# The turn of the modulation rows into per-channel shift and scale columns, through PSUM transposes

A Trainium2 kernel in Tile, reviewed for correctness before it was run.

## The reference

~~~python
import jax
import jax.numpy as jnp
from jax import lax
import numpy as np
D_MODEL = 1024
BATCH = 1
SEQ = 512
DEPTH = 1
CTX_LEN = 256
GRID_W = 64
CHUNK = 64
EPS = 1e-6
RET_HEADS = 4
RET_DK = 256
RET_DV = 512
RET_QK = RET_HEADS * RET_DK
RET_V = RET_HEADS * RET_DV
ROPE_THETA = 10000.0
ROPE_FREQS = RET_DK // 4
SSD_INNER = 2 * D_MODEL
SSD_HEADDIM = 64
SSD_HEADS = SSD_INNER // SSD_HEADDIM
SSD_GROUPS = 8
SSD_HPG = SSD_HEADS // SSD_GROUPS
SSD_STATE = 128
SSD_BC = SSD_GROUPS * SSD_STATE
SSD_CONV_W = 5
SSD_CONV_DIM = SSD_INNER + 2 * SSD_BC
SSD_NORM_GROUP = SSD_INNER // SSD_GROUPS
N_BRANCH = 2
IN_SIZES = (RET_QK, RET_QK, RET_V, RET_V, SSD_INNER, SSD_CONV_DIM, 2 * SSD_HEADS, N_BRANCH * D_MODEL)
IN_OFFSETS = tuple(int(o) for o in np.cumsum(IN_SIZES)[:-1])
IN_DIM = int(sum(IN_SIZES))
kernel_name = 'hybrid_retention_ssd_dit_layer'
def rmsnorm(x, w):
    xf = x.astype(jnp.float32)
    return xf * lax.rsqrt(jnp.mean(xf * xf, axis=-1, keepdims=True) + EPS) * w.astype(jnp.float32)
def grid_rope_tables(n_tokens):
    rows = n_tokens // GRID_W
    row = jnp.repeat(jnp.arange(rows, dtype=jnp.float32), GRID_W)
    col = jnp.tile(jnp.arange(GRID_W, dtype=jnp.float32), rows)
    inv_freq = ROPE_THETA ** (-jnp.arange(ROPE_FREQS, dtype=jnp.float32) / ROPE_FREQS)
    ang = jnp.stack([row[:, None] * inv_freq, col[:, None] * inv_freq], axis=1)
    return jnp.cos(ang), jnp.sin(ang)
def apply_grid_rope(x, cos, sin):
    b, L, h, d = x.shape
    xb = x.reshape(b, L, h, 2, 2, ROPE_FREQS)
    x1, x2 = xb[..., 0, :], xb[..., 1, :]
    cs, sn = cos[None, :, None], sin[None, :, None]
    return jnp.stack([x1 * cs - x2 * sn, x1 * sn + x2 * cs], axis=-2).reshape(b, L, h, d)
def dwconv_centred(x, w, bias):
    ch = x.shape[-1]
    y = lax.conv_general_dilated(x, w[:, None, :].astype(x.dtype), (1,),
                                 [(SSD_CONV_W // 2, SSD_CONV_W // 2)],
                                 dimension_numbers=('NWC', 'WIO', 'NWC'), feature_group_count=ch)
    return y + bias
def chunk_scan(q, k, v, log_a, s0, include_diag):
    f32 = jnp.float32
    b, L, g, n = q.shape
    r, p = v.shape[-2:]
    nc = L // CHUNK
    qc = q.astype(f32).reshape(b, nc, CHUNK, g, n)
    kc = k.astype(f32).reshape(b, nc, CHUNK, g, n)
    vc = v.astype(f32).reshape(b, nc, CHUNK, g, r, p)
    acum = jnp.cumsum(log_a.astype(f32).reshape(b, nc, CHUNK, g, r), axis=2)
    idx = jnp.arange(CHUNK)
    mask = (idx[:, None] >= idx[None, :]) if include_diag else (idx[:, None] > idx[None, :])
    seg = acum[:, :, :, None] - acum[:, :, None, :]
    decay = jnp.exp(jnp.where(mask[:, :, None, None], seg, -jnp.inf))
    scores = jnp.einsum('bcign,bcjgn->bcijg', qc, kc)
    y_intra = jnp.einsum('bcijgr,bcjgrp->bcigrp', scores[..., None] * decay, vc)
    def step(s, inp):
        q_ch, k_ch, v_ch, a_ch = inp
        y_inter = jnp.einsum('bign,bgrpn->bigrp', q_ch, s) * jnp.exp(a_ch)[..., None]
        to_end = jnp.exp(a_ch[:, -1:] - a_ch)
        s_new = (jnp.exp(a_ch[:, -1])[..., None, None] * s
                 + jnp.einsum('bjgn,bjgrp->bgrpn', k_ch, to_end[..., None] * v_ch))
        return s_new, y_inter
    chunk_major = lambda t: jnp.moveaxis(t, 1, 0)
    s_final, y_inter = lax.scan(step, s0, (chunk_major(qc), chunk_major(kc), chunk_major(vc), chunk_major(acum)))
    y = y_intra + jnp.moveaxis(y_inter, 0, 1)
    return y.reshape(b, L, g, r, p), s_final
def bidir_scan(q_c, k_c, v_c, a_c, q_l, k_l, v_l, a_l):
    b, _, g, n = q_c.shape
    r, p = v_c[0].shape[-2:]
    s0 = jnp.zeros((b, g, r, p, n), jnp.float32)
    flip = lambda t: jnp.flip(t, axis=1)
    yc_f, sc_f = chunk_scan(q_c, k_c, v_c[0], a_c[0], s0, True)
    yl_f, _ = chunk_scan(q_l, k_l, v_l[0], a_l[0], sc_f, True)
    yc_b, sc_b = chunk_scan(flip(q_c), flip(k_c), flip(v_c[1]), flip(a_c[1]), s0, False)
    yl_b, _ = chunk_scan(flip(q_l), flip(k_l), flip(v_l[1]), flip(a_l[1]), sc_b, False)
    return yc_f + flip(yc_b), yl_f + flip(yl_b)
def retention_inputs(q, k, v, log_gamma, rope):
    b, L, _ = q.shape
    q = q.reshape(b, L, RET_HEADS, RET_DK) * (RET_DK ** -0.5)
    k = k.reshape(b, L, RET_HEADS, RET_DK)
    if rope is not None:
        q = apply_grid_rope(q, rope[0], rope[1])
        k = apply_grid_rope(k, rope[0], rope[1])
    v = v.reshape(b, L, RET_HEADS, 1, RET_DV)
    a = tuple(jnp.broadcast_to(log_gamma[d][None, None, :, None], (b, L, RET_HEADS, 1)) for d in range(2))
    return q, k, (v, v), a
def ssd_inputs(xbc, dt_raw, p):
    f32 = jnp.float32
    b, L, _ = xbc.shape
    xbc = jax.nn.silu(dwconv_centred(xbc, p['ssd_conv_w'], p['ssd_conv_b']))
    xs, bm, cm = jnp.split(xbc, [SSD_INNER, SSD_INNER + SSD_BC], axis=-1)
    xs = xs.reshape(b, L, SSD_GROUPS, SSD_HPG, SSD_HEADDIM)
    bm = bm.reshape(b, L, SSD_GROUPS, SSD_STATE)
    cm = cm.reshape(b, L, SSD_GROUPS, SSD_STATE)
    dt = jax.nn.softplus(dt_raw.astype(f32).reshape(b, L, 2, SSD_HEADS) + p['ssd_dt_bias'].astype(f32))
    A = -jnp.exp(p['ssd_a_log'].astype(f32))
    a = tuple((dt[:, :, d] * A[d]).reshape(b, L, SSD_GROUPS, SSD_HPG) for d in range(2))
    v = tuple(xs * dt[:, :, d].reshape(b, L, SSD_GROUPS, SSD_HPG)[..., None] for d in range(2))
    return cm, bm, v, a, xs
def merge_branches(y_ret, g_ret, y_ssd, x_ssd, z, gates, p):
    b, L = g_ret.shape[:2]
    yr = y_ret.reshape(b, L, RET_HEADS, RET_DV)
    mu = jnp.mean(yr, axis=-1, keepdims=True)
    var = jnp.mean(jnp.square(yr - mu), axis=-1, keepdims=True)
    yr = ((yr - mu) * lax.rsqrt(var + EPS)).reshape(b, L, RET_V) * p['ret_gn_w']
    o_ret = (yr * jax.nn.silu(g_ret)) @ p['w_ret_o']
    ys = y_ssd + p['ssd_D'].reshape(SSD_GROUPS, SSD_HPG)[:, :, None] * x_ssd
    ys = (ys.reshape(b, L, SSD_INNER) * jax.nn.silu(z)).reshape(b, L, SSD_GROUPS, SSD_NORM_GROUP)
    ys = (ys * lax.rsqrt(jnp.mean(ys * ys, axis=-1, keepdims=True) + EPS)).reshape(b, L, SSD_INNER)
    o_ssd = (ys * p['ssd_norm_w']) @ p['w_ssd_o']
    g_r, g_s = jnp.split(gates, 2, axis=-1)
    return (jax.nn.sigmoid(g_r) * o_ret + jax.nn.sigmoid(g_s) * o_ssd) @ p['w_out']
def hybrid_layer(x, xc, mod_l, mod_c, p, rope, update_ctx):
    shift_l, scale_l, gate_l = jnp.split(mod_l[:, None, :], 3, axis=-1)
    shift_c, scale_c, gate_c = jnp.split(mod_c[None, None, :], 3, axis=-1)
    h_l = rmsnorm(x, p['norm_pre']) * (1.0 + scale_l) + shift_l
    h_c = rmsnorm(xc, p['norm_pre']) * (1.0 + scale_c) + shift_c
    q_l, k_l, v_l, g_l, z_l, xbc_l, dt_l, gt_l = jnp.split(h_l @ p['w_in'], IN_OFFSETS, axis=-1)
    q_c, k_c, v_c, g_c, z_c, xbc_c, dt_c, gt_c = jnp.split(h_c @ p['w_in'], IN_OFFSETS, axis=-1)
    log_gamma = jax.nn.log_sigmoid(p['ret_decay'].astype(jnp.float32))
    rq_c, rk_c, rv_c, ra_c = retention_inputs(q_c, k_c, v_c, log_gamma, None)
    rq_l, rk_l, rv_l, ra_l = retention_inputs(q_l, k_l, v_l, log_gamma, rope)
    yr_c, yr_l = bidir_scan(rq_c, rk_c, rv_c, ra_c, rq_l, rk_l, rv_l, ra_l)
    sc_c, sb_c, sv_c, sa_c, sx_c = ssd_inputs(xbc_c, dt_c, p)
    sc_l, sb_l, sv_l, sa_l, sx_l = ssd_inputs(xbc_l, dt_l, p)
    ys_c, ys_l = bidir_scan(sc_c, sb_c, sv_c, sa_c, sc_l, sb_l, sv_l, sa_l)
    out_l = merge_branches(yr_l, g_l, ys_l, sx_l, z_l, gt_l, p)
    x_new = (x + gate_l * rmsnorm(out_l, p['norm_post'])).astype(x.dtype)
    if update_ctx:
        out_c = merge_branches(yr_c, g_c, ys_c, sx_c, z_c, gt_c, p)
        xc = (xc + gate_c * rmsnorm(out_c, p['norm_post'])).astype(xc.dtype)
    return x_new, xc
def setup_inputs(seed: int = 0) -> dict:
    key = jax.random.key(seed)
    ks = jax.random.split(key, 20)
    nrm = lambda k, shape, scale: jax.random.normal(k, shape, jnp.float32) * scale
    x = nrm(ks[0], (BATCH, SEQ, D_MODEL), 1.0)
    c = nrm(ks[1], (BATCH, D_MODEL), 1.0)
    ctx = nrm(ks[2], (BATCH, CTX_LEN, D_MODEL), 1.0)
    c_ctx = nrm(ks[3], (D_MODEL,), 1.0)
    w_mod = nrm(ks[4], (DEPTH, D_MODEL, 3 * D_MODEL), 0.5 * D_MODEL ** -0.5)
    b_mod = nrm(ks[5], (DEPTH, 3 * D_MODEL), 0.02)
    norm_pre_w = 1.0 + nrm(ks[6], (DEPTH, D_MODEL), 0.02)
    norm_post_w = 1.0 + nrm(ks[7], (DEPTH, D_MODEL), 0.02)
    w_in = nrm(ks[8], (DEPTH, D_MODEL, IN_DIM), D_MODEL ** -0.5)
    gamma0 = 1.0 - 2.0 ** (-5.0 - np.arange(RET_HEADS))
    ret_decay = (jnp.asarray(np.log(gamma0 / (1.0 - gamma0)), jnp.float32)[None, None, :]
                 + nrm(ks[9], (DEPTH, 2, RET_HEADS), 0.1))
    ret_gn_w = 1.0 + nrm(ks[10], (DEPTH, RET_V), 0.02)
    ssd_conv_w = nrm(ks[11], (DEPTH, SSD_CONV_W, SSD_CONV_DIM), SSD_CONV_W ** -0.5)
    ssd_conv_b = nrm(ks[12], (DEPTH, SSD_CONV_DIM), 0.02)
    dt0 = jnp.exp(jax.random.uniform(ks[13], (DEPTH, 2, SSD_HEADS), jnp.float32,
                                     float(np.log(1e-3)), float(np.log(1e-1))))
    ssd_dt_bias = dt0 + jnp.log(-jnp.expm1(-dt0))
    ssd_a_log = jnp.log(jax.random.uniform(ks[14], (DEPTH, 2, SSD_HEADS), jnp.float32, 1.0, 16.0))
    ssd_D = 1.0 + nrm(ks[15], (DEPTH, SSD_HEADS), 0.1)
    ssd_norm_w = 1.0 + nrm(ks[16], (DEPTH, SSD_INNER), 0.02)
    w_ret_o = nrm(ks[17], (DEPTH, RET_V, D_MODEL), RET_V ** -0.5)
    w_ssd_o = nrm(ks[18], (DEPTH, SSD_INNER, D_MODEL), SSD_INNER ** -0.5)
    w_out = nrm(ks[19], (DEPTH, D_MODEL, D_MODEL), D_MODEL ** -0.5)
    return {'x': x, 'c': c, 'ctx': ctx, 'c_ctx': c_ctx, 'w_mod': w_mod, 'b_mod': b_mod,
            'norm_pre_w': norm_pre_w, 'norm_post_w': norm_post_w, 'w_in': w_in,
            'ret_decay': ret_decay, 'ret_gn_w': ret_gn_w, 'ssd_conv_w': ssd_conv_w,
            'ssd_conv_b': ssd_conv_b, 'ssd_dt_bias': ssd_dt_bias, 'ssd_a_log': ssd_a_log,
            'ssd_D': ssd_D, 'ssd_norm_w': ssd_norm_w, 'w_ret_o': w_ret_o, 'w_ssd_o': w_ssd_o,
            'w_out': w_out}
def reference(x, c, ctx, c_ctx, w_mod, b_mod, norm_pre_w, norm_post_w, w_in, ret_decay, ret_gn_w,
              ssd_conv_w, ssd_conv_b, ssd_dt_bias, ssd_a_log, ssd_D, ssd_norm_w, w_ret_o, w_ssd_o, w_out):
    rope = grid_rope_tables(x.shape[1])
    silu_c = jax.nn.silu(c.astype(jnp.float32))
    silu_cc = jax.nn.silu(c_ctx.astype(jnp.float32))
    xl, xc = x, ctx
    for layer in range(DEPTH):
        p = {'norm_pre': norm_pre_w[layer], 'norm_post': norm_post_w[layer], 'w_in': w_in[layer],
             'ret_decay': ret_decay[layer], 'ret_gn_w': ret_gn_w[layer],
             'ssd_conv_w': ssd_conv_w[layer], 'ssd_conv_b': ssd_conv_b[layer],
             'ssd_dt_bias': ssd_dt_bias[layer], 'ssd_a_log': ssd_a_log[layer], 'ssd_D': ssd_D[layer],
             'ssd_norm_w': ssd_norm_w[layer], 'w_ret_o': w_ret_o[layer], 'w_ssd_o': w_ssd_o[layer],
             'w_out': w_out[layer]}
        mod_l = silu_c @ w_mod[layer] + b_mod[layer]
        mod_c = silu_cc @ w_mod[layer] + b_mod[layer]
        xl, xc = hybrid_layer(xl, xc, mod_l, mod_c, p, rope, layer < DEPTH - 1)
    return xl
_first_inputs = setup_inputs
def setup_inputs(seed=0):
    import zlib
    import numpy as np
    out = dict(_first_inputs(seed))
    spreads = {}
    factors = {'norm_pre_w': 5.928,
     'norm_post_w': 26.069,
     'ret_gn_w': 25.455,
     'ssd_conv_b': 64.0,
     'ssd_D': 64.0,
     'ssd_norm_w': 64.0}
    for name, (base, spread) in spreads.items():
        noise = np.random.default_rng([zlib.crc32(name.encode()), seed]).standard_normal(out[name].shape)
        drawn = base * np.exp(spread * noise) if base else spread * noise
        out[name] = jnp.asarray(drawn.astype(out[name].dtype))
    for name, factor in factors.items():
        out[name] = (out[name] * factor).astype(out[name].dtype)
    return out
_drawn_inputs = setup_inputs
def setup_inputs(seed=0):
    import zlib
    import numpy as np
    out = dict(_drawn_inputs(seed))
    spreads = {}
    factors = {'norm_post_w': 9.113, 'ret_gn_w': 13.404, 'ssd_D': 43.0, 'ssd_norm_w': 23.613}
    for name, (base, spread) in spreads.items():
        noise = np.random.default_rng([zlib.crc32(name.encode()), seed]).standard_normal(out[name].shape)
        drawn = base * np.exp(spread * noise) if base else spread * noise
        out[name] = jnp.asarray(drawn.astype(out[name].dtype))
    for name, factor in factors.items():
        out[name] = (out[name] * factor).astype(out[name].dtype)
    return out
~~~

## The kernel before

This version failed with a data race:

~~~text
PsumBankConflict: PSUM bank conflict (core 0): PE WRITE(pj_257) and the earlier PE WRITE(pj_257) both use PSUM bank 4, partitions 0-31, and nothing orders them: the earlier instruction is PE instruction #68 and engine PE is only synchronized with PE instructions through #62. PSUM collision: two Tensor Engine matmuls from different row tiles (stationary operands at SBUF partitions 0 and 64, tiling mode 32x128) write the same PSUM bank quadrant (partitions 0-127 and 0-127) without ordering. The PE array runs different row tiles of one tiling mode concurrently; on trn2 this is NRT error 1004 (PSUM_COLLISION) at 4 or more fp32 columns per matmul and silently wrong sums at 1-2 columns. Order the two with a semaphore wait, or put them on different banks. (neuron-cc's scheduler fences such pairs, in a pass concourse does not run; Tile serializes the accesses to each PSUM bank.)
Prior Instruction I-265 :  PE Matmult out=[dt.float32@pj_257_set+6:[[32, 128], [1, 2]]] in=[dt.float32@ident_68_set:[[128, 2], [1, 2]], dt.float32@modrow_136_set+384:[[1024, 2], [1, 128]]] start_tensor_calc=True stop_tensor_calc=True is_transpose=True tile_size=(32, 128) tile_position=(0, 0) 
Current Instruction I-266 :  PE Matmult wait:S[DVE_49]>=14 out=[dt.float32@pj_257_set+8:[[32, 128], [1, 2]]] in=[dt.float32@ident_68_set+8256:[[128, 2], [1, 2]], dt.float32@modrow_136_set+65536:[[1024, 2], [1, 128]]] start_tensor_calc=True stop_tensor_calc=True is_transpose=True tile_size=(32, 128) tile_position=(64, 0) 
~~~

Parts that the change does not touch are left out, as marked.

~~~python
from contextlib import ExitStack
import concourse.bass as bass
import concourse.tile as tile
from concourse import mybir
from concourse._compat import with_exitstack
F32 = mybir.dt.float32
F32R = mybir.dt.float32r
U32 = mybir.dt.uint32
AF = mybir.ActivationFunctionType
ALU = mybir.AluOpType
P = 128
D = 1024
KT = 8
LT = 512
LC = 256
NT = LT + LC
EPS = 1e-6
PADW = 776
CONVW = 772
UNIT = 1024
V_C = 0
V_BSH = V_C + 16
V_BSC = V_BSH + 8
V_NPRE = V_BSC + 8
V_GN = V_NPRE + 8
V_CW = V_GN + 16
V_CB = V_CW + 160
V_D = V_CB + 32
V_SN = V_D + 16
V_DTB = V_SN + 16
V_AL = V_DTB + 1
V_RD = V_AL + 1
V_N = V_RD + 8
T_QC0 = 0
T_QS0 = 8
T_KC0 = 16
T_KS0 = 24
T_QC1 = 32
T_QS1 = 96
T_KC1 = 160
T_KS1 = 224
T_ID = 288
T_DEL = T_ID + 128
T_N = T_DEL + 1408
def bc(ap, axis, n):
    shape = list(ap.shape)
    return ap.unsqueeze(axis).broadcast_to(shape[:axis] + [n] + shape[axis:])
def rev(ap):
    (ps, pn), (s, n) = list(ap.ap)
    return bass.AP(tensor=ap.tensor, offset=ap.offset + (n - 1) * s, ap=[[ps, pn], [-s, n]])
@with_exitstack
def hybrid_layer_kernel(ctx: ExitStack, tc: tile.TileContext, x, xc, vec, tab, msk, w_mod, bgate, npost,
                        w_q, w_k, w_v, w_g, w_z, w_xs, w_b, w_c, w_dt, w_gt, w_ro, w_so, w_out, w_gate, out):
    nc = tc.nc
    PS = bass.MemoryType.PSUM
    cp = ctx.enter_context(tc.tile_pool(name="cp", bufs=1))
    wp = ctx.enter_context(tc.tile_pool(name="wp", bufs=3))
    dp = ctx.enter_context(tc.tile_pool(name="dp", bufs=1, space=bass.MemoryType.DRAM))
    pp = ctx.enter_context(tc.tile_pool(name="pp", bufs=4, space=PS))
    hstack = ctx.enter_context(ExitStack())
    def bank(shape=(P, 512)):
        return pp.tile(list(shape), F32, name="pj", tag="pj")
    def bank2(shape=(P, 512)):
        return pp.tile(list(shape), F32, name="pb", tag="pb")
    def ct(shape, name, dt=F32):
        return cp.tile(shape, dt, name=name, tag=name)
    vt = ct([P, V_N], "vt")
    nc.sync.dma_start(vt, vec)
    ident = ct([P, P], "ident")
    nc.sync.dma_start(ident, tab[:, T_ID:T_ID + P])
    nhalf = ct([P, 1], "nhalf")
    nc.gpsimd.memset(nhalf, -0.5)
    onesq = ct([P, P], "onesq")
    nc.gpsimd.memset(onesq, 1.0)
    wtok = ct([P, 6, 64], "wtok")
    ctok = ct([P, 2, 6, 64], "ctok")
    csil = ct([P, 16], "csil")
    etb = ct([P, 64, 4], "etb")
    nc.vector.tensor_scalar(vt[:, V_GN:V_GN + 16], vt[:, V_GN:V_GN + 16], 0.5, None, ALU.mult)
    nc.vector.tensor_scalar(vt[:, V_D:V_D + 16], vt[:, V_D:V_D + 16], 4.0, None, ALU.mult)
    shifts = ct([P, KT, 2], "shifts")
    scales = ct([P, KT, 2], "scales")
    rows_d = dp.tile([32, 4, 512], F32, name="rows_d", tag="rows_d")
    tot_d = dp.tile([64, 4], F32, name="tot_d", tag="tot_d")
    u_d = [[dp.tile([P, 512], F32, name=f"u{b}_{i}_d", tag=f"u{b}_{i}_d") for i in range(16)] for b in range(2)]
    ssq_d = dp.tile([8, LT], F32, name="ssq_d", tag="ssq_d")
    rst_d = dp.tile([8, LT], F32, name="rst_d", tag="rst_d")
    def col(i):
        return vt[:, i:i + 1]
    hp = hstack.enter_context(tc.tile_pool(name="hp", bufs=1))
    hh = hp.tile([P, KT, NT], F32R, name="hh", tag="hh")
    hl = hp.tile([P, KT, NT], F32R, name="hl", tag="hl")
    def wunit(src, eng=None):
        raw = wp.tile([P, UNIT], F32, name="wraw", tag="wraw")
        nc.sync.dma_start(raw, src)
        hi = wp.tile([P, UNIT], F32R, name="whi", tag="whi")
        lo = wp.tile([P, UNIT], F32R, name="wlo", tag="wlo")
        nc.scalar.copy(hi, raw)
        (eng or nc.vector).tensor_tensor(lo, raw, hi.bitcast(F32), ALU.subtract)
        return hi, lo
    def mm3(ps, pairs):
        n = len(pairs)
        for i, (a, b) in enumerate(pairs):
            ah, al = a
            bh, bl = b
            nc.tensor.matmul(ps, ah, bh, start=(i == 0), stop=False)
            nc.tensor.matmul(ps, ah, bl, start=False, stop=False)
            nc.tensor.matmul(ps, al, bh, start=False, stop=(i == n - 1))
    def projw(w, n=P):
        hi, lo = w
        hv = hi.rearrange("p (k c) -> p k c", k=KT)
        lv = lo.rearrange("p (k c) -> p k c", k=KT)
        return [(hv[:, k, :n], lv[:, k, :n]) for k in range(KT)]
    def hsl(lo_t, n):
        return [(hh[:, k, lo_t:lo_t + n], hl[:, k, lo_t:lo_t + n]) for k in range(KT)]
    def proj(ps, wk, t0, n):
        mm3(ps, list(zip(wk, hsl(t0, n))))
    def split(hi, lo, src, eng=None):
        nc.scalar.copy(hi, src)
        (eng or nc.vector).tensor_tensor(lo, src, hi.bitcast(F32), ALU.subtract)
    def log1p_exp(pool, y, e, shape, tag):
        s = pool.tile(shape, F32, name=f"{tag}s", tag=f"{tag}s")
        s2 = pool.tile(shape, F32, name=f"{tag}s2", tag=f"{tag}s2")
        nc.vector.tensor_scalar(s2, e, 2.0, None, ALU.add)
        nc.vector.reciprocal(s, s2)
        nc.vector.tensor_tensor(s, s, e, ALU.mult)
        nc.vector.tensor_tensor(s2, s, s, ALU.mult)
        nc.vector.tensor_scalar(y, s2, 1.0 / 17.0, None, ALU.mult)
        for k in range(7, 0, -1):
            nc.vector.scalar_tensor_tensor(y, y, 1.0 / (2 * k + 1), s2, ALU.add, ALU.mult)
        nc.vector.scalar_tensor_tensor(y, y, 1.0, s, ALU.add, ALU.mult)
        nc.vector.tensor_scalar(y, y, 2.0, None, ALU.mult)
    def rstd(dst, src, scale, eps):
        nc.gpsimd.tensor_scalar(dst, src, scale, eps, ALU.mult, ALU.add)
        nc.gpsimd.tensor_tensor(dst, dst, nhalf.broadcast_to(list(dst.shape)), ALU.pow)
    with ExitStack() as st:
        p0 = st.enter_context(tc.tile_pool(name="p0", bufs=1))
        pw = st.enter_context(tc.tile_pool(name="pw", bufs=3))
        px = st.enter_context(tc.tile_pool(name="px", bufs=3))
        th = p0.tile([P, 16], F32, name="csth", tag="csth")
        nc.scalar.activation(th, vt[:, V_C:V_C + 16], AF.Tanh, scale=0.5)
        nc.vector.scalar_tensor_tensor(csil, th, 1.0, vt[:, V_C:V_C + 16], ALU.add, ALU.mult)
        nc.vector.tensor_scalar(csil, csil, 0.5, None, ALU.mult)
        modrow = p0.tile([P, 2, 512], F32, name="modrow", tag="modrow")
        xn = p0.tile([P, 6, D], F32, name="xn", tag="xn")
        xt = p0.tile([P, KT, NT], F32, name="xt", tag="xt")
        ssq = p0.tile([P, 6], F32, name="ssq", tag="ssq")
        rs = p0.tile([P, 6], F32, name="rs", tag="rs")
        pmod = [bank2() for _ in range(2)]
        def modk(k):
            wt = pw.tile([P, 4, 512], F32, name="wmod", tag="wmod")
            nc.sync.dma_start(wt, w_mod[k])
            for b in range(4):
                q0 = 64 * (b % 2)
                nc.tensor.matmul(pmod[b // 2][q0:q0 + 2, :], csil[:, 2 * k:2 * k + 2], wt[:, b, :],
                                 start=(k == 0), stop=(k == KT - 1))
        def rows(t0, n):
            for i in range(t0, t0 + n):
                nc.sync.dma_start(xn[:, i, :], x[i * P:(i + 1) * P, :] if i < 4 else xc[(i - 4) * P:(i - 3) * P, :])
                junk = px.tile([P, D], F32, name="junk", tag="junk")
                nc.scalar.activation(junk, xn[:, i, :], AF.Square, accum_out=ssq[:, i:i + 1])
            rstd(rs[:, t0:t0 + n], ssq[:, t0:t0 + n], 1.0 / D, EPS)
            for i in range(t0, t0 + n):
                nc.vector.tensor_scalar(xn[:, i, :], xn[:, i, :], rs[:, i:i + 1], None, ALU.mult)
        def turn(t0, n):
            for k in range(KT):
                ps = bank([P, n * P])
                for i in range(n):
                    nc.tensor.transpose(ps[:, i * P:(i + 1) * P], xn[:, t0 + i, k * P:(k + 1) * P], ident)
                if k % 2:
                    nc.scalar.copy(xt[:, k, t0 * P:(t0 + n) * P], ps)
                else:
                    nc.vector.tensor_copy(xt[:, k, t0 * P:(t0 + n) * P], ps)
        rows(0, 4)
        for k in range(3):
            modk(k)
        turn(0, 4)
        for k in range(3, KT):
            modk(k)
        pmt = bank([P, 16, 2])
        for b in range(4):
            q0 = 64 * (b % 2)
            (nc.vector.tensor_copy if b % 2 else nc.scalar.copy)(modrow[q0:q0 + 2, b // 2, :], pmod[b // 2][q0:q0 + 2, :])
        for i in range(16):
            b, c0 = i // 4, (i % 4) * P
            q0 = 64 * (b % 2)
            nc.tensor.transpose(pmt[:, i, :], modrow[q0:q0 + 2, b // 2, c0:c0 + P], ident[q0:q0 + 2, q0:q0 + 2])
        nc.vector.tensor_tensor(shifts, pmt[:, 0:8, :], bc(vt[:, V_BSH:V_BSH + 8], 2, 2), ALU.add)
        nc.vector.tensor_tensor(scales, pmt[:, 8:16, :], bc(vt[:, V_BSC:V_BSC + 8], 2, 2), ALU.add)
        nc.vector.scalar_tensor_tensor(scales, scales, 1.0, bc(vt[:, V_NPRE:V_NPRE + 8], 2, 2), ALU.add, ALU.mult)
        def modulate(j, t0, n):
            for k in range(KT):
                hf = xt[:, k, t0:t0 + n]
                hhk = hh[:, k, t0:t0 + n]
                nc.vector.tensor_scalar(hf, hf, scales[:, k, j:j + 1], shifts[:, k, j:j + 1], ALU.mult, ALU.add)
                nc.scalar.copy(hhk, hf)
                eng = nc.vector if k % 2 == 0 else nc.gpsimd
                eng.tensor_tensor(hl[:, k, t0:t0 + n], hf, hhk.bitcast(F32), ALU.subtract)
        modulate(0, 0, LT)
        rows(4, 2)
        turn(4, 2)
        modulate(1, LT, LC)
    with ExitStack() as st:
        rc = st.enter_context(tc.tile_pool(name="rc", bufs=1))
        r1 = st.enter_context(tc.tile_pool(name="r1", bufs=1))
        r2 = st.enter_context(tc.tile_pool(name="r2", bufs=2))
        tb = rc.tile([P, T_ID], F32, name="tb", tag="tb")
        nc.sync.dma_start(tb, tab[:, 0:T_ID])
        delta = rc.tile([P, 1408], F32, name="delta", tag="delta")
        nc.sync.dma_start(delta, tab[:, T_DEL:T_DEL + 1408])
        lg = rc.tile([P, 8], F32, name="lg", tag="lg")
        la = rc.tile([P, 8], F32, name="la", tag="la")
        rd = vt[:, V_RD:V_RD + 8]
        nc.scalar.activation(la, rd, AF.Abs)
        nc.scalar.activation(la, la, AF.Exp, scale=-1.0)
        lp = rc.tile([P, 8], F32, name="lp", tag="lp")
        log1p_exp(rc, lp, la, [P, 8], "lg")
        nc.vector.scalar_tensor_tensor(lg, rd, 0.0, lp, ALU.min, ALU.subtract)
        nlg = rc.tile([P, 8], F32, name="nlg", tag="nlg")
        nc.vector.tensor_scalar(nlg, lg, -1.0, None, ALU.mult)
        qh = r1.tile([P, 2, LT], F32R, name="qh", tag="qh")
        ql = r1.tile([P, 2, LT], F32R, name="ql", tag="ql")
        kh = r1.tile([P, 2, NT], F32R, name="kh", tag="kh")
        kl = r1.tile([P, 2, NT], F32R, name="kl", tag="kl")
        vh = r1.tile([P, 6, 512], F32R, name="vh", tag="vh")
        vl = r1.tile([P, 6, 512], F32R, name="vl", tag="vl")
        def rope(ps, c, t_cos, t_sin, hi, lo):
            sw = r2.tile([P, LT], F32, name="sw", tag="sw")
            nc.scalar.copy(sw[0:64, :], ps[64:128, :])
            nc.scalar.copy(sw[64:128, :], ps[0:64, :])
            t1 = r2.tile([P, LT], F32, name="t1", tag="t1")
            if c == 0:
                cosb = bc(tb[:, t_cos:t_cos + 8], 2, 64)
                sinb = bc(tb[:, t_sin:t_sin + 8], 2, 64)
            else:
                cosb = bc(tb[:, t_cos:t_cos + 64], 1, 8)
                sinb = bc(tb[:, t_sin:t_sin + 64], 1, 8)
            v3 = lambda a: a.rearrange("p (r c) -> p r c", r=8)
            nc.vector.tensor_tensor(v3(t1), v3(ps), cosb, ALU.mult)
            nc.gpsimd.tensor_tensor(v3(sw), v3(sw), sinb, ALU.mult)
            nc.vector.tensor_tensor(t1, t1, sw, ALU.add)
            split(hi, lo, t1)
        def qkv(h):
            for c in range(2):
                wk = projw(wunit(w_q[h * 2 + c]))
                ps = bank()
                proj(ps, wk, 0, LT)
                rope(ps, c, (T_QC0, T_QC1)[c], (T_QS0, T_QS1)[c], qh[:, c, :], ql[:, c, :])
            for c in range(2):
                wk = projw(wunit(w_k[h * 2 + c]))
                ps = bank()
                proj(ps, wk, 0, LT)
                rope(ps, c, (T_KC0, T_KC1)[c], (T_KS0, T_KS1)[c], kh[:, c, 0:LT], kl[:, c, 0:LT])
                ps = bank([P, LC])
                proj(ps, wk, LT, LC)
                split(kh[:, c, LT:], kl[:, c, LT:], ps)
            for b in range(2):
                ws = [wunit(w_v[h * 2 + b, half]) for half in range(2)]
                wv = []
                for hi, lo in ws:
                    a = hi.rearrange("p (k c) -> p k c", k=4)
                    l = lo.rearrange("p (k c) -> p k c", k=4)
                    wv += [(a[:, k, :], l[:, k, :]) for k in range(4)]
                for tp in range(3):
                    ps = bank([P, 2, 256])
                    for j in range(2):
                        mm3(ps[:, j, :], list(zip(hsl((2 * tp + j) * P, P), wv)))
                    split(vh[:, 2 * tp:2 * tp + 2, b * 256:(b + 1) * 256],
                          vl[:, 2 * tp:2 * tp + 2, b * 256:(b + 1) * 256], ps)
        def strip(h):
            e1 = r1.tile([P, 1408], F32, name="strip", tag="strip")
            nc.vector.tensor_scalar(e1, delta, lg[:, h:h + 1], None, ALU.mult)
            nc.vector.scalar_tensor_tensor(e1, delta, nlg[:, 4 + h:5 + h], e1, ALU.mult, ALU.min)
            nc.scalar.activation(e1, e1, AF.Exp)
            ec = r1.tile([P, 2, LT], F32, name="ec", tag="ec")
            for j in range(2):
                a, b = 896 - 128 * j, 128 - 128 * j
                nc.gpsimd.tensor_tensor(ec[:, j, :], e1[:, a:a + LT], e1[:, b:b + LT], ALU.add)
            return e1, ec
        def attention(h, e1, ec):
            py = [bank2() for _ in range(4)]
            aq = []
            def scores(i):
                ps = bank()
                sl = slice(i * P, (i + 1) * P)
                mm3(ps, [((kh[:, c, sl], kl[:, c, sl]), (qh[:, c, :], ql[:, c, :])) for c in range(2)])
                dec = e1[:, 640 - 128 * i:640 - 128 * i + LT] if i < 4 else ec[:, i - 4, :]
                a = r2.tile([P, LT], F32, name="a", tag="a")
                nc.vector.tensor_tensor(a, ps, dec, ALU.mult)
                ah = r2.tile([P, LT], F32R, name="ah", tag="ah")
                al = r2.tile([P, LT], F32R, name="al", tag="al")
                split(ah, al, a)
                aq.append((ah, al))
            def av(i):
                ah, al = aq[i]
                for j in range(4):
                    sl = slice(j * P, (j + 1) * P)
                    nc.tensor.matmul(py[j], ah[:, sl], vh[:, i, :], start=(i == 0), stop=False)
                    nc.tensor.matmul(py[j], ah[:, sl], vl[:, i, :], start=False, stop=False)
                    nc.tensor.matmul(py[j], al[:, sl], vh[:, i, :], start=False, stop=(i == 5))
            scores(0)
            for i in range(6):
                if i < 5:
                    scores(i + 1)
                av(i)
            return py
        def norm(py):
            yn = r1.tile([P, 4, 512], F32, name="yn", tag="yn")
            mv = r2.tile([P, 4, 2], F32, name="mv", tag="mv")
            rs = r2.tile([P, 4], F32, name="rsr", tag="rsr")
            for j in range(4):
                s6 = r2.tile([P, 6], F32, name="s6", tag="s6")
                nc.vector.bn_stats(s6, py[j])
                nc.vector.bn_aggr(mv[:, j, :], s6)
            nc.gpsimd.tensor_scalar(rs, mv[:, :, 1], EPS, None, ALU.add)
            nc.gpsimd.tensor_tensor(rs, rs, nhalf.broadcast_to([P, 4]), ALU.pow)
            for j in range(4):
                nc.vector.tensor_scalar(yn[:, j, :], py[j], mv[:, j, 0:1], rs[:, j:j + 1], ALU.subtract, ALU.mult)
            return yn
        def gproj(h):
            g2 = r1.tile([P, 4, LT], F32, name="g2", tag="g2")
            for d in range(4):
                wk = projw(wunit(w_g[h * 4 + d]))
                ps = bank()
                proj(ps, wk, 0, LT)
                th = r2.tile([P, LT], F32, name="gth", tag="sw")
                nc.scalar.activation(th, ps, AF.Tanh, scale=0.5)
                nc.vector.scalar_tensor_tensor(g2[:, d, :], th, 1.0, ps, ALU.add, ALU.mult)
            return g2
        def finish(h, yn, g2):
            for d in range(4):
                ps = bank()
                for j in range(4):
                    nc.tensor.transpose(ps[:, j * P:(j + 1) * P], yn[:, j, d * P:(d + 1) * P], ident)
                u = r2.tile([P, LT], F32, name="u", tag="t1")
                nc.vector.scalar_tensor_tensor(u, ps, col(V_GN + h * 4 + d), g2[:, d, :], ALU.mult, ALU.mult)
                nc.sync.dma_start(u_d[0][h * 4 + d], u)
        def stepsizes():
            sp = st.enter_context(tc.tile_pool(name="sp", bufs=1))
            t = lambda n, w=384: sp.tile([P, w], F32, name=n, tag=n)
            wk = projw(wunit(w_dt), 64)
            u = t("dtu")
            ps = bank([64, LT])
            proj(ps, wk, 0, LT)
            nc.scalar.copy(u[0:64, :], ps[:, 0:384])
            nc.scalar.copy(u[64:128, 0:128], ps[:, 384:512])
            ps = bank([64, LC])
            proj(ps, wk, LT, LC)
            nc.scalar.copy(u[64:128, 128:384], ps)
            e = t("dte")
            nc.scalar.activation(e, u, AF.Abs, bias=col(V_DTB))
            nc.scalar.activation(e, e, AF.Exp, scale=-1.0)
            nc.vector.tensor_scalar(u, u, col(V_DTB), 0.0, ALU.add, ALU.max)
            dt = t("dt")
            log1p_exp(sp, dt, e, [P, 384], "dt")
            nc.vector.tensor_tensor(dt, dt, u, ALU.add)
            av = t("dta", 1)
            nc.scalar.activation(av, col(V_AL), AF.Exp)
            nc.vector.tensor_scalar(av, av, -1.0, None, ALU.mult)
            a = u
            nc.vector.tensor_scalar(a, dt, av, None, ALU.mult)
            m = t("dtm")
            nc.gpsimd.memset(m, 1.0)
            v6 = lambda ap: ap.rearrange("p (c t) -> p c t", t=64)
            fwd = (slice(0, 32), slice(64, 96))
            bwd = (slice(32, 64), slice(96, 128))
            cum = t("cum")
            tot = t("tot", 6)
# ... lines 369 to 380 left out
            for half in range(2):
                n = 3 - 2 * half
                f, b = fwd[half], bwd[half]
                pr = lambda ap: ap[:, 0:2 * n].rearrange("p (c s) -> p c s", s=2)
                nc.vector.tensor_copy(pr(toend)[f, :, 0], pr(tot)[f, :, 1])
                nc.vector.tensor_copy(pr(start)[f, :, 1], pr(tot)[f, :, 0])
# ... lines 387 to 398 left out
            ec = t("ecum")
            nc.vector.tensor_tensor(v6(ec), v6(cum), bc(start, 2, 64), ALU.add)
            nc.scalar.activation(ec, ec, AF.Exp)
            rest = t("rest")
            nc.vector.tensor_tensor(v6(rest), bc(tot, 2, 64), v6(cum), ALU.subtract)
            ew = t("ew")
            nc.vector.tensor_tensor(v6(ew), v6(rest), bc(toend, 2, 64), ALU.add)
            nc.scalar.activation(ew, ew, AF.Exp)
            nc.vector.tensor_tensor(ew, ew, dt, ALU.mult)
# ... lines 408 to 417 left out
            nc.vector.tensor_copy(far, ln)
            pr = lambda ap: ap.rearrange("p (c s t) -> p c s t", s=2, t=64)
            for f in fwd:
                nc.vector.tensor_copy(pr(far)[f, :, 0, :], pr(rest)[f, :, 0, :])
# ... lines 422 to 431 left out
            for i, src in enumerate((ew, ln, far)):
                ps = bank([P, 3, P])
                for w in range(3):
                    nc.tensor.transpose(ps[:, w, :], src[:, w * P:(w + 1) * P], ident)
                view = lambda ap: ap.rearrange("p (s w) c -> p s w c", s=2)
                pv = ps.rearrange("p w (s c) -> p s w c", s=2)
                if i == 0:
# ... lines 439 to 458 left out
    with ExitStack() as st:
        s1 = st.enter_context(tc.tile_pool(name="s1", bufs=1))
        s2 = st.enter_context(tc.tile_pool(name="s2", bufs=2))
        s3 = st.enter_context(tc.tile_pool(name="s3", bufs=3))
        sA = st.enter_context(tc.tile_pool(name="sA", bufs=1))
        sbx = st.enter_context(ExitStack())
        sB = sbx.enter_context(tc.tile_pool(name="sB", bufs=1, side="right"))
        maskL = s1.tile([P, 512], U32, name="maskL", tag="maskL")
        nc.sync.dma_start(maskL, msk)
        raws = [s1.tile([P, PADW], F32, name=f"raw{i}", tag=f"raw{i}") for i in range(2)]
        rawc = s1.tile([P, 516], F32, name="rawc", tag="rawc")
# ... lines 470 to 476 left out
        def conv_tile(src, ctile, dst, both):
            wk = projw(wunit(src))
            ps = bank()
            proj(ps, wk, 0, LT)
            if both:
                raw = raws[nraw[0] % 2]
                nraw[0] += 1
                n = CONVW
                pc = bank([P, LC])
                proj(pc, wk, LT, LC)
                nc.scalar.copy(raw[:, 518:774], pc)
# ... lines 488 to 491 left out
            acc = s2.tile([P, CONVW], F32, name="cacc", tag="cacc")[:, :n]
# ... lines 493 to 496 left out
            th = s1.tile([P, CONVW], F32, name="cth", tag="cth")[:, :n]
            nc.scalar.activation(th, acc, AF.Tanh, scale=0.5)
            nc.vector.scalar_tensor_tensor(dst, th, 1.0, acc, ALU.add, ALU.mult)
        def group_proj(g, res):
            sg = sA if g % 2 else sB
            x2 = sg.tile([P, 2, CONVW], F32, name="x2", tag="x2")
            b2 = sg.tile([P, CONVW], F32, name="b2", tag="b2")
            c2 = sg.tile([P, LT], F32, name="c2", tag="c2")
            z2 = sg.tile([P, 2, LT], F32, name="z2", tag="z2")
# ... lines 506 to 513 left out
            for j in range(2):
                wk = projw(wunit(w_z[2 * g + j]))
                ps = bank()
                proj(ps, wk, 0, LT)
                th = s1.tile([P, CONVW], F32, name="cth", tag="cth")[:, :LT]
# ... lines 519 to 522 left out
        def group_scan(g, x2, b2, c2, z2):
            xtok = s1.tile([P, 4, 256], F32, name="xtok", tag="xtok")
            btok = s1.tile([P, 6, P], F32, name="btok", tag="btok")
            vw = {}
            def tokens(i):
                c0 = i * P if i < 4 else 516 + (i - 4) * P
                pt = bank([P, 3, P])
                for j, s in enumerate((x2[:, 0, :], x2[:, 1, :], b2)):
                    nc.tensor.transpose(pt[:, j, :], s[:, c0:c0 + P], ident)
                nc.scalar.copy(btok[:, i, :], pt[:, 2, :])
                if i < 4:
                    nc.scalar.copy(xtok[:, i, :], pt[:, 0:2, :].rearrange("p a b -> p (a b)"))
                v = s3.tile([P, 2, 4, 64], F32, name="vw", tag="vw")
                dirs = {0: slice(0, 1), 3: slice(1, 2)}.get(i, slice(0, 2))
                nd = dirs.stop - dirs.start
                w = wtok[:, i, :].rearrange("p (d h) -> p d h", d=2)[:, dirs, 4 * g:4 * g + 4]
                xv = pt[:, 0:2, :].rearrange("p a (b c) -> p (a b) c", c=64)
                nc.vector.tensor_tensor(v[:, dirs], bc(xv, 1, nd), bc(w, 3, 64), ALU.mult)
                vw[i] = v
            sts = [s1.tile([P, 512], F32, name=f"st{i}", tag=f"st{i}") for i in range(4)]
            etv = etb.rearrange("p (d h) c -> p d h c", d=2)
            def step(i):
                f, b = i, 3 - i
                pu = bank()
                nc.tensor.matmul(pu[:, 0:256], btok[:, f, :], vw[f][:, 0].rearrange("p h c -> p (h c)"), start=True, stop=True)
                nc.tensor.matmul(pu[:, 256:512], btok[:, b, :], vw[b][:, 1].rearrange("p h c -> p (h c)"), start=True, stop=True)
                for d, j in ((0, f), (1, b)):
                    sv = lambda s: s[:, d * 256:(d + 1) * 256].rearrange("p (h c) -> p h c", h=4)
                    nc.gpsimd.tensor_tensor(sv(sts[i + 1]), sv(sts[i]), bc(etv[:, d, 4 * g:4 * g + 4, j], 2, 64), ALU.mult)
                nc.vector.tensor_tensor(sts[i + 1], sts[i + 1], pu, ALU.add)
            psc = []
            def scores():
                ps = bank2([P, 4, P])
                for c in range(4):
                    sl = slice(c * P, (c + 1) * P)
                    nc.tensor.matmul(ps[:, c, :], b2[:, sl], c2[:, sl], start=True, stop=True)
                psc.append(ps)
            py = [bank2() for _ in range(2)]
            v64 = lambda ap: ap.rearrange("p (c s t) -> p c s t", s=2, t=64)
            ready = {}
            def weights(i):
                h = 4 * g + i
                rows = s2.tile([P, 4, 512], F32, name="rows", tag="rows")
                nc.sync.dma_start(rows, rows_d[h].partition_broadcast(P))
                es = []
                for d in range(2):
                    e = s2.tile([P, LT], F32, name=f"e{d}", tag=f"e{d}")
                    cb = ctok[:, :, 0:4, d * 32 + h].rearrange("p s c -> p c s")
                    nc.gpsimd.tensor_tensor(v64(e), v64(rows[:, d, :]), bc(cb, 3, 64), ALU.add)
                    es.append(e)
                wgt = es[0]
# ... lines 574 to 577 left out
                for d in range(2):
                    c = s2.tile([P, LT], F32, name=f"cd{d}", tag=f"cd{d}")
# ... lines 580 to 582 left out
            def outputs(i):
                wgt, cd = ready.pop(i)
                pr, q0, x0 = i // 2, 64 * (i % 2), i * 64
                for c in range(4):
                    sl = slice(c * P, (c + 1) * P)
                    o = py[pr][q0:q0 + 64, sl]
                    nc.tensor.matmul(o, sts[c][:, x0:x0 + 64], cd[0][:, sl], start=True, stop=False)
                    nc.tensor.matmul(o, sts[3 - c][:, 256 + x0:256 + x0 + 64], cd[1][:, sl], start=False, stop=False)
                    nc.tensor.matmul(o, xtok[:, c, x0:x0 + 64], wgt[:, sl], start=False, stop=True)
            tokens(4)
            tokens(5)
            yield
            while late:
                late.pop()()
            pu = bank()
            for i in (4, 5):
                nc.tensor.matmul(pu, btok[:, i, :], vw[i].rearrange("p d h c -> p (d h c)"), start=(i == 4), stop=(i == 5))
            nc.scalar.copy(sts[0], pu)
            tokens(0)
# ... lines 602 to 621 left out
            ys = s1.tile([P, 2, LT], F32, name="ys", tag="ys")
            sq = [s2.tile([P, LT], F32, name=f"cd{j}", tag=f"cd{j}") for j in range(2)]
# ... lines 624 to 630 left out
            def total():
                pq = bank([1, 512])
                nc.tensor.matmul(pq, onesq[:, 0:1], sq[0], start=True, stop=True)
                rs = s1.tile([1, LT], F32, name="rss", tag="rss")
                nc.scalar.copy(rs, pq)
# ... lines 636 to 641 left out
        def gates(b, dst):
            for d in range(KT):
                wk = projw(wunit(w_gt[b * KT + d]))
                ps = bank()
                proj(ps, wk, 0, LT)
                nc.scalar.activation(dst[:, d, :], ps, AF.Tanh, scale=0.5)
# ... lines 648 to 655 left out
        for g in range(8):
# ... lines 657 to 659 left out
            else:
                sbx.close()
                fr = fstack.enter_context(tc.tile_pool(name="fr", bufs=1, side="right"))
                gr = fr.tile([P, KT, LT], F32, name="gr", tag="gr")
# ... lines 664 to 667 left out
    fp = fstack.enter_context(tc.tile_pool(name="fp", bufs=1, side="right"))
    f2 = fstack.enter_context(tc.tile_pool(name="f2", bufs=2, side="right"))
    gs = fp.tile([P, KT, LT], F32, name="gs", tag="gs")
    sst = fp.tile([P, 32], F32, name="sst", tag="sst")
    def pair_of(i, pool, shape=(P, 2, LT)):
        return [pool.tile(list(shape), F32R, name=f"{n}{i}", tag=f"{n}{i}") for n in ("uh", "ul")]
    def load_u(b, slots):
        us = []
        for i in range(16):
            raw = f2.tile([P, LT], F32, name="uraw", tag="uraw")
# ... lines 678 to 680 left out
            if b == 1:
                if i % 2 == 0:
                    rsb = f2.tile([P, LT], F32, name="rsb", tag="rsb")
# ... lines 684 to 688 left out
    def project(wsrc, d, us):
        wk = projw(wunit(wsrc[d, 0])) + projw(wunit(wsrc[d, 1]))
        ps = bank()
        mm3(ps, list(zip(wk, us)))
        return ps
    tok = lambda t: t[:, :].rearrange("g (c p) -> p (g c)", p=P)
    us = load_u(0, lambda i: pair_of(i, fp))
    drain(gates(1, gs))
    nc.sync.dma_start(sst, tok(ssq_d))
# ... lines 698 to 700 left out
    f1 = fstack.enter_context(tc.tile_pool(name="f1", bufs=1))
    for d in range(KT):
        ps = project(w_ro, d, us)
        nc.vector.scalar_tensor_tensor(gr[:, d, :], gr[:, d, :], 1.0, ps, ALU.add, ALU.mult)
        if d == 0:
            nus = load_u(1, lambda i: pair_of(i, f1) if i < 6 else pair_of(i - 6, fp))
    us = nus
    mg = []
# ... lines 709 to 711 left out
    gbc = fp.tile([P, D], F32, name="gbc", tag="uh6")
    nbc = fp.tile([P, D], F32, name="nbc", tag="ul6")
    for d in range(KT):
        ps = project(w_so, d, us)
        t = f2.tile([P, LT], F32, name="uraw", tag="uraw")
# ... lines 717 to 719 left out
        raw = wp.tile([P, D], F32, name="wraw", tag="wraw")
# ... lines 721 to 729 left out
    for k in range(KT):
        raw = wp.tile([P, UNIT], F32, name="wraw", tag="wraw")
# ... lines 732 to 736 left out
    for e in range(2):
        ec = slice(e * 512, (e + 1) * 512)
        ps = bank()
        nc.tensor.matmul(ps, onesq, gbc[:, ec], start=True, stop=True)
        nc.vector.tensor_tensor(nbc[:, ec], nbc[:, ec], ps, ALU.mult)
    def products(pss, i, k, es):
        sl = slice(i * P, (i + 1) * P)
        for e in es:
            ec = slice(e * 512, (e + 1) * 512)
            for j, (a, b) in enumerate(((0, 0), (1, 0), (0, 1))):
                nc.tensor.matmul(pss[e], mg[k][a][:, sl], wo[k][b][:, ec], start=(k == 0 and j == 0),
                                 stop=(k == KT - 1 and j == 2))
    def finish_rows(i, pss):
        sl = slice(i * P, (i + 1) * P)
        xr = gs[:, 2 * i:2 * i + 2, :].rearrange("p a b -> p (a b)")
        nc.sync.dma_start(xr, x[sl, :])
        sq = f2.tile([P, 4], F32, name="osq", tag="osq")
# ... lines 754 to 758 left out
        for e in range(2):
            ec = slice(e * 512, (e + 1) * 512)
            nc.vector.scalar_tensor_tensor(o[:, ec], pss[e], sq[:, 3:4], nbc[:, ec], ALU.mult, ALU.mult)
            nc.vector.tensor_tensor(o[:, ec], o[:, ec], xr[:, ec], ALU.add)
# ... lines 763 to 769 left out
    for i in range(2, 4):
        pss = [bank() for _ in range(2)]
        for e in range(2):
            for k in range(KT):
                products(pss, i, k, (e,))
        finish_rows(i, pss)
_NAMES = ["x", "xc", "vec", "tab", "msk", "w_mod", "bgate", "npost", "w_q", "w_k", "w_v", "w_g", "w_z", "w_xs",
          "w_b", "w_c", "w_dt", "w_gt", "w_ro", "w_so", "w_out", "w_gate"]
_OUTS = [((512, 1024), "float32")]
def _layout(i):
# ... lines 780 to 810 left out
    v[:, V_C + 1:V_C + 16:2] = chan(a["c_ctx"])
    v[:, V_BSH:V_BSH + 8] = chan(bm[:1024])
    v[:, V_BSC:V_BSC + 8] = chan(bm[1024:2048])
    v[:, V_NPRE:V_NPRE + 8] = chan(a["norm_pre_w"][0])
    v[:, V_GN:V_GN + 16] = chan(a["ret_gn_w"][0])
    v[:, V_CW:V_CW + 160] = a["ssd_conv_w"][0].reshape(5, 32, P).transpose(2, 1, 0).reshape(P, 160)
# ... lines 817 to 819 left out
    v[:, V_DTB] = np.tile(a["ssd_dt_bias"][0].reshape(-1), 2)
    v[:, V_AL] = np.tile(a["ssd_a_log"][0].reshape(-1), 2)
# ... lines 822 to 826 left out
    for ax, n in ((0, 8), (1, 64)):
        ang = (np.arange(n, dtype=f)[None, :] * np.tile(inv, 2)[:, None]).astype(np.float64)
        for qk, s in ((0, 1.0 / 16.0), (1, 1.0)):
            c0 = ((T_QC0, T_QC1), (T_KC0, T_KC1))[qk][ax]
            s0 = ((T_QS0, T_QS1), (T_KS0, T_KS1))[qk][ax]
            t[:, c0:c0 + n] = np.cos(ang).astype(f) * f(s)
            t[:, s0:s0 + n] = (np.sin(ang) * sgn).astype(f) * f(s)
    t[:, T_ID:T_ID + P] = np.eye(P)
    t[:, T_DEL:] = np.arange(1408)[None, :] - 640 - np.arange(P)[:, None]
    r["tab"] = t
    r["msk"] = np.tile((np.arange(P)[None, :] < np.arange(P)[:, None]).astype(np.uint32), (1, 4))
    return r
def kernel(**inputs):
# ... lines 840 to 845 left out
    for name in _NAMES:
        a = _np.ascontiguousarray(laid[name])
        arrays[f"in_{name}_dram"] = a
        args.append(nc.dram_tensor(f"in_{name}_dram", a.shape, mybir.dt.from_np(a.dtype), kind="ExternalInput").ap())
    for j, (shape, dtype) in enumerate(_OUTS):
        args.append(nc.dram_tensor(f"out_{j}_dram", shape, mybir.dt.from_np(_np.dtype(dtype)), kind="ExternalOutput").ap())
# ... lines 852 to 856 left out
~~~

## The change

The modulation vector comes out of the projection as rows at partitions 0-1 and 64-65, and has to become per-channel columns in `shifts` and `scales`. The change groups the sixteen small transposes by the partition their source rows start at and gives each group its own PSUM tile. Transposes from different row tiles of the PE array then never share a PSUM tile. Each group produces four shift chunks and four scale chunks, and the bias and pre-norm weight are folded in per half.

~~~diff
--- before.py
+++ after.py
@@ -176,19 +176,24 @@
             modk(k)
         turn(0, 4)
         for k in range(3, KT):
             modk(k)
-        pmt = bank([P, 16, 2])
         for b in range(4):
             q0 = 64 * (b % 2)
             (nc.vector.tensor_copy if b % 2 else nc.scalar.copy)(modrow[q0:q0 + 2, b // 2, :], pmod[b // 2][q0:q0 + 2, :])
-        for i in range(16):
-            b, c0 = i // 4, (i % 4) * P
-            q0 = 64 * (b % 2)
-            nc.tensor.transpose(pmt[:, i, :], modrow[q0:q0 + 2, b // 2, c0:c0 + P], ident[q0:q0 + 2, q0:q0 + 2])
-        nc.vector.tensor_tensor(shifts, pmt[:, 0:8, :], bc(vt[:, V_BSH:V_BSH + 8], 2, 2), ALU.add)
-        nc.vector.tensor_tensor(scales, pmt[:, 8:16, :], bc(vt[:, V_BSC:V_BSC + 8], 2, 2), ALU.add)
-        nc.vector.scalar_tensor_tensor(scales, scales, 1.0, bc(vt[:, V_NPRE:V_NPRE + 8], 2, 2), ALU.add, ALU.mult)
+        for j in range(2):
+            q0 = 64 * j
+            pmt = bank([P, 2, 4, 2])
+            for b in range(2):
+                for i in range(4):
+                    nc.tensor.transpose(pmt[:, b, i, :], modrow[q0:q0 + 2, b, i * P:(i + 1) * P],
+                                        ident[q0:q0 + 2, q0:q0 + 2])
+            c4 = slice(4 * j, 4 * j + 4)
+            sc = scales[:, c4, :]
+            vec4 = lambda c: bc(vt[:, c + 4 * j:c + 4 * j + 4], 2, 2)
+            nc.vector.tensor_tensor(shifts[:, c4, :], pmt[:, 0], vec4(V_BSH), ALU.add)
+            nc.vector.tensor_tensor(sc, pmt[:, 1], vec4(V_BSC), ALU.add)
+            nc.vector.scalar_tensor_tensor(sc, sc, 1.0, vec4(V_NPRE), ALU.add, ALU.mult)
         def modulate(j, t0, n):
             for k in range(KT):
                 hf = xt[:, k, t0:t0 + n]
                 hhk = hh[:, k, t0:t0 + n]
~~~

## The check

The check is the build for the chip, then a run in the instruction-level simulator with its race detector on. The run must end, and the outputs must be finite and agree with the reference within bounds. The ways it can end:

A. it passes
B. a data race: two accesses to the same memory (SBUF, PSUM or DRAM) that nothing orders, a PSUM bank conflict among them
C. a semaphore race: a wait that different increments can meet, or an increment or clear that is not ordered with a wait and can change what the wait sees
D. deadlock or hang: instructions wait on each other for ever, whether the build finds the cycle, the simulator stops, or the run times out
E. NaN or inf turns up in an output or on the way
F. wrong values: finite, but they differ from the reference by more than the check allows
G. a read of memory that was never written or still holds another tile's data, or an access out of bounds
H. the build refuses the kernel: no space, an operand or instruction that the hardware rules do not allow, or a check of the builder such as low-precision accumulation
I. the chip stops the program with an error

## The review, before the run

**PSUM bank against row tile (highest risk).** The failed run had `tile_position=(0, 0)` and `(64, 0)` writing one `pj` bank with only PE program order between them. Now `q0 = 64 * j` is fixed for the life of one `pmt = bank([P, 2, 4, 2])`. All eight transposes of a tile take `modrow[q0:q0 + 2, ...]` and `ident[q0:q0 + 2, q0:q0 + 2]`, so they use one row tile.

If the two tiles hold different slots, the banks differ. If the second tile takes the first one's slot, its first write waits for the release. The release depends on the DVE reads `pmt[:, 0]` and `pmt[:, 1]`, which wait for the PE writes, so PE to DVE to PE is a real semaphore chain. The same holds against the `turn` tiles before and after, which are evacuated by ACT or DVE copies before their slot is reused.

**Other row-tile mixes.** In the visible code the other matmuls contract over 128 partitions, among them `modk`, `proj`, `scores`, `step`, `outputs`, `total` and the `onesq` broadcast. `pmod[b // 2][q0:q0 + 2, :]` and `py[pr][q0:q0 + 64, sl]` differ in column tile only. They write different quadrants, so a `start` in one does not clear the other's bits; the PSUM page of the Trainium skill gives the zero region as bank by written quadrants. The failing run had already executed the `modk` matmuls: 12 before `turn`, 32 transposes, then 20, so the reported PE #68 is the fourth small transpose.

**DVE read beside PE write in one bank.** `shifts` needs only `pmt[:, 0]`, while the `b = 1` transposes write the same bank. They come earlier in program order, and accesses of different engines to one PSUM tile are serialised by bank. The old code had the same shape with `pmt[:, 0:8]`.

**Slots and deadlock.** `pp` has four `pj` and four `pb` slots, eight banks in all. `pmod` holds two `pb` slots and `pmt` at most two `pj` slots. Every earlier `pj` tile is released by a copy that needs nothing from `pmt`, so no cycle appears.

**Index mapping.** The old block was `b' = 0..3`, stored at partition `64 * (b' % 2)` and slot `b' // 2`. The new pair is `j = b' % 2`, `b = b' // 2`.
- `j=0, b=0` is block 0, shift chunks 0-3. `j=1, b=0` is block 1, shift chunks 4-7.
- `j=0, b=1` is block 2, scale chunks 0-3. `j=1, b=1` is block 3, scale chunks 4-7.

With `c4 = slice(4 * j, 4 * j + 4)`, chunk `4j + i` lands in the right place and all eight are covered. `vec4` slices `vt` at `c + 4 * j`, which matches. The lambda is called in the same trip, so late binding of `j` is harmless.

**Shapes.** `pmt[:, 0]`, `shifts[:, c4, :]` and `vec4(...)` are all `[P, 4, 2]`. Each transpose writes `[P, 2]` from `[2, 128]`. Each `pmt` tile is 16 fp32 per partition, far below a bank. Partial indexing of a 4-D tile is already used in `vw[f][:, 0]`.

**Uninitialised reads.** `modrow` is written only at partitions 0-1 and 64-65, for both middle indices, and read only there. All 16 columns of each `pmt` tile are written before DVE reads them. Each `start` clears written bits, not data, and nothing accumulates.

**Numerics.** The arithmetic is unchanged: add bias, then `(scale + 1) * npre` in place on `sc`. The halves are disjoint and both precede `modulate` in program order. DVE takes at most one PSUM operand per instruction here.

**Least trusted place.** The least trusted code is everything after this point, not the new loop. The earlier run stopped here, so it tells nothing about the scan, gating and output phases, and several of their lines are not shown. The visible parts of those phases show no fault: groups are opened and closed in order, quadrants are disjoint, and tiles go through pools.

Chances: A 83%, B 5%, C 1%, D 2%, E 1%, F 4%, G 2%, H 1%, I 1%.

Forecast: A.

## The result

The version passed the check.

## Why

The earlier run decides what had to change. Its report sets a write at `pj_257_set+6` with `tile_position=(0, 0)` against one at `pj_257_set+8` with `tile_position=(64, 0)`. Each old transpose wrote two columns at `pmt[:, i, :]`, so these are `i = 3` and `i = 4`, the step from block 0 to block 1. There `q0 = 64 * (b % 2)` moved from 0 to 64 while the bank stayed the same. The only wait on the later write was `wait:S[DVE_49]>=14`. That orders PE behind a DVE instruction and says nothing about the preceding transpose. Program order on one engine was therefore not enough for two row tiles.

**One row tile per PSUM tile.** The new code puts `q0 = 64 * j` and `pmt = bank([P, 2, 4, 2])` in the same loop over `j`. All eight transposes of a tile read `modrow[q0:q0 + 2, ...]` and `ident[q0:q0 + 2, q0:q0 + 2]` at one start partition. If the two tiles lie in different slots, they lie in different banks. If the second takes over the first one's slot, its first write must wait for the DVE reads of `pmt[:, 0]` and `pmt[:, 1]`, and those wait for the PE writes. Making `j` the inner loop over one shared tile, with no DVE read between the two row tiles, would bring the old conflict back (not run).

**Neighbours in the same pool.** The `pj` tiles before and after come from `turn`. Each is emptied by `nc.scalar.copy` or `nc.vector.tensor_copy` before its slot can go round. Their transposes contract over 128 partitions, which is another tiling of the array; the report speaks of row tiles of one tiling mode.

**Where the columns land.** The copy into `modrow` keeps block `b` at partition `64 * (b % 2)`, middle index `b // 2`. In the new loop `j` is the partition half and `b` the middle index:
- block 0 (`j=0, b=0`) gives shift chunks 0-3;
- block 1 (`j=1, b=0`) gives shift chunks 4-7;
- block 2 (`j=0, b=1`) gives scale chunks 0-3;
- block 3 (`j=1, b=1`) gives scale chunks 4-7.

So `c4 = slice(4 * j, 4 * j + 4)` and the offset `c + 4 * j` in `vec4` agree, and the two trips fill all eight chunks. Swapping `j` and `b` in the source would leave every shape legal, but would exchange shift chunks 4-7 with scale chunks 0-3, and would put two row tiles into each `pmt` again (not run).

**Accumulation bits and fill.** Nothing accumulates in `pmt`. Each transpose writes its own two columns, and the eight columns of each half are written before DVE reads that half. `modrow` is read only at partitions 0-1 and 64-65, the ones that were copied in.

**Order before use.** The in-place `(scale + 1) * npre` on `sc` touches only its own half. Both halves come in program order before `modulate`, which reads `scales[:, k, j:j + 1]`.

The pass also covers every later phase, which the earlier run never reached. It does not show which slots the two `pmt` tiles received, so it does not tell whether the release chain was exercised or whether separate banks alone kept them apart. It also does not show how far inside the bounds the outputs lie.

## On a chip

No chip run is shown. The tool message and the Trainium skill's PSUM page agree that two row tiles colliding at 1-2 columns give silently wrong sums, and these transposes write two columns each, so on a chip only the values would expose a remaining overlap. The printed code leaves none visible, and the run, which also covered the left-out lines, reported none. The chip's own activation-table rounding is not settled by a simulator pass.

## The review in hindsight

The forecast was right. The deciding step was "`q0 = 64 * j` is fixed for the life of one `pmt = bank([P, 2, 4, 2])`", followed by treating both slot cases: different banks, or a PE to DVE to PE chain through the release. That closes the reported cause without needing to know the slot assignment.

The count that makes PE #68 the fourth small transpose is borne out by the report itself, since `+6` at two columns each is `i = 3`. The block-to-chunk table was the second thing that mattered, because a wrong mapping would have built and run.

One small gap remains. The list of 128-partition contractions leaves out, among others, the transposes in `turn`, `finish`, `stepsizes` and `tokens`, which share the `pj` tag with `pmt`. They are full-height in the printed code, so the conclusion stands. Placing the least trust in the later phases was fair, since the earlier run stopped before them.

## What to carry to other kernels

When small matmuls or transposes take operands from different start partitions, list the start partition of every one that writes a given PSUM bank. If a bank quadrant sees more than one row tile of one tiling mode, program order on the Tensor Engine does not separate them: the tool message asks for different banks, or for a semaphore wait that orders the later write behind the earlier one. When the loop is regrouped to do this, write out the old and new index of each block, because a swapped index can keep every shape legal.
